# A change to a kernel

A Trainium2 kernel in raw Bass. Each change is traced through the code before it is run; then its result is given, and at the end why.

## The inputs

From the reference program:

~~~python
D_MODEL = 1024
BATCH = 1
SEQ = 256
DEPTH = 1
GRID_W = 64
CTX_LEN = 256
HGRN_HEADS = 8
HGRN_EXPAND = 128
HGRN_DIM = HGRN_HEADS * HGRN_EXPAND
HGRN_HEAD_V = HGRN_DIM // HGRN_HEADS
CONV_DIM = D_MODEL
CONV_WIDTH = 31
FFN_DIM = 2816
N_MOD = 9
IN_COLS = 5 * HGRN_DIM + 2 * CONV_DIM
EPS = 1e-6
kernel_name = "hybrid_hgrn2_conformer_dit_block"
_drawn_inputs = setup_inputs
def setup_inputs(seed: int = 0) -> dict:
    key = jax.random.key(seed)
    ks = jax.random.split(key, 32)
    nrm = lambda k, shape, s: jax.random.normal(k, shape, jnp.float32) * s
    D, L = D_MODEL, DEPTH
    lb_base = jnp.linspace(-1.0, 1.0, L + 1, dtype=jnp.float32)[:, None, None]
    return {
        "x": nrm(ks[0], (BATCH, SEQ, D), 1.0),
        "c": nrm(ks[1], (BATCH, D), 1.0),
        "ctx": nrm(ks[2], (BATCH, CTX_LEN, D), 1.0),
        "c_ctx": nrm(ks[3], (D,), 1.0),
        "w_ada": nrm(ks[4], (L, D, N_MOD * D), D ** -0.5),
        "b_ada": nrm(ks[5], (L, N_MOD * D), 0.02),
        "norm_ffn1": 1.0 + nrm(ks[6], (L, D), 0.05),
        "w_ffn1_up": nrm(ks[7], (L, D, 2 * FFN_DIM), D ** -0.5),
        "w_ffn1_down": nrm(ks[8], (L, FFN_DIM, D), FFN_DIM ** -0.5),
        "norm_mix": 1.0 + nrm(ks[9], (L, D), 0.05),
        "w_in": nrm(ks[10], (L, D, IN_COLS), D ** -0.5),
        "lb_logits": lb_base + nrm(ks[11], (L + 1, 2, HGRN_DIM), 0.1),
        "hgrn_norm": 1.0 + nrm(ks[12], (L, HGRN_HEAD_V), 0.05),
        "w_dw": nrm(ks[13], (L, CONV_WIDTH, CONV_DIM), CONV_WIDTH ** -0.5),
        "b_dw": nrm(ks[14], (L, CONV_DIM), 0.02),
        "conv_ln_g": 1.0 + nrm(ks[15], (L, CONV_DIM), 0.05),
        "conv_ln_b": nrm(ks[16], (L, CONV_DIM), 0.02),
        "w_proj_a": nrm(ks[17], (L, HGRN_DIM, D), HGRN_DIM ** -0.5),
        "w_proj_b": nrm(ks[18], (L, CONV_DIM, D), CONV_DIM ** -0.5),
        "w_gate": nrm(ks[19], (L, D, 2 * D), D ** -0.5),
        "b_gate": nrm(ks[20], (L, 2 * D), 0.02),
        "w_o": nrm(ks[21], (L, D, D), D ** -0.5),
        "norm_ffn2": 1.0 + nrm(ks[22], (L, D), 0.05),
        "w_ffn2_up": nrm(ks[23], (L, D, 2 * FFN_DIM), D ** -0.5),
        "w_ffn2_down": nrm(ks[24], (L, FFN_DIM, D), FFN_DIM ** -0.5),
        "final_norm": 1.0 + nrm(ks[25], (D,), 0.05),
    }
def setup_inputs(seed=0):
    import zlib
    import numpy as np
    out = dict(_drawn_inputs(seed))
    spreads = {}
    factors = {'ctx': 8.0,
     'c_ctx': 8.0,
     'norm_mix': 2.928,
     'hgrn_norm': 4.674,
     'b_dw': 8.0,
     'conv_ln_g': 16.849,
     'conv_ln_b': 42.33,
     'b_gate': 8.0,
     'norm_ffn2': 3.007}
    for name, (base, spread) in spreads.items():
        noise = np.random.default_rng([zlib.crc32(name.encode()), seed]).standard_normal(out[name].shape)
        drawn = base * np.exp(spread * noise) if base else spread * noise
        out[name] = __import__('jax').numpy.asarray(drawn.astype(out[name].dtype))
    for name, factor in factors.items():
        out[name] = (out[name] * factor).astype(out[name].dtype)
    return out
~~~

## The kernel

This version passes the check below. Parts that the changes do not touch are left out, as marked.

~~~python
from contextlib import ExitStack
import numpy as np
import concourse.bass as bass
from concourse import mybir
F32 = mybir.dt.float32
F32R = mybir.dt.float32r
U8 = mybir.dt.uint8
ACT = mybir.ActivationFunctionType
ALU = mybir.AluOpType
AX = mybir.AxisListType
P = 128
D = 1024
KC = D // P
T = 256
F = 2816
FC = F // P
# ... lines 17 to 20 left out
ADA = 72
# ... lines 22 to 25 left out
V_BADA, V_BGATE, V_LB, V_HN = 32, 104, 120, 152
V_BDW, V_LNG, V_LNB, V_END = 153, 161, 169, 177
UP1, DOWN1, GLU, VV, ZZ, QQ, GO, GA, PB, PA, WO, UP2, DOWN2, UNITS = (
    0, 44, 68, 84, 92, 108, 116, 124, 132, 148, 156, 164, 208, 232)
(G_UP1, G_DOWN1, G_GLU, G_V, G_Z, G_Q, G_GO, G_GA, G_PB, G_PA, G_WO, G_UP2, G_DOWN2) = (
    0, 22, 30, 38, 40, 56, 64, 72, 80, 88, 96, 104, 126)
DOWN_K = (8, 8, 6)
ADA_FIRST = 16
ADA_PE = 12
ADA_GROUPS = ADA_PE // 4
ADA_UP = 44
ADA_BOTH = 24
def down_units():
    for c in range(KC):
        k0 = 0
        for k in DOWN_K:
            yield c, k0, k
            k0 += k
def ada_beside(c):
    a = ADA_FIRST + ADA_UP + c + c // 2
    return range(a, a + 1 + c % 2)
def ahead(units, after):
# ... lines 48 to 53 stand in the diff
        def sem(name):
            return ctx.enter_context(nc.semaphore(name))
        base = (nc.sbuf_base + 31) // 32 * 32
        slab = ctx.enter_context(nc.sbuf_tensor("slab", [P, (nc.sbuf_usable_end - base) // 4 - 16], F32))
        def at(name, shape, offset, dt=F32):
            return nc.alloc_sbuf_tensor_at(name, [P, *shape], dt, offset=base + offset)
        KB = 1024
        h = at("h", [2, KC, T], 0)
        uh = at("uh", [2, KC, T], 16 * KB, F32R)
        ul = at("ul", [2, KC, T], 32 * KB, F32R)
# ... lines 64 to 66 left out
        M = 96 * KB
        junk0 = at("junk0", [D], M + 16 * KB)
# ... lines 69 to 72 left out
        t_first = at("t_first", [2, KC, T], M)
        act_h = at("act_h", [FC, 2, T], M, F32R)
        act_l = at("act_l", [FC, 2, T], M + 44 * KB, F32R)
# ... lines 76 to 104 left out
        ta = at("ta", [2, 512], M + 96 * KB)
        tb = at("tb", [2, 512], M + 100 * KB)
        ssq = at("ssq", [512], M + 104 * KB)
        rstd = at("rstd", [512], M + 106 * KB)
# ... lines 109 to 112 left out
        vecs = at("vecs", [V_END], S0)
        wdw = at("wdw", [TAPS, KC], S0 + 736)
        masks = at("masks", [7, P], S0 + 736, U8)
        mod = at("mod", [ADA, 2], S0 + 1760)
# ... lines 117 to 121 left out
        scale = at("scale", [3, KC, 2], S0 + 2976)
        half_gate = at("half_gate", [2, KC, 2], S0 + 3168)
        lbt = at("lbt", [6, 16], S0 + 3296)
        eps = at("eps", [1], S0 + 3680)
        ps = ctx.enter_context(nc.psum_tensor("ps", [P, 8, 512], F32))
# ... lines 127 to 134 left out
        unit_done = sem("unit_done")
# ... lines 136 to 139 left out
        dot_both, dot_made = sem("dot_both"), sem("dot_made")
        dots_read = sem("dots_read")
        c_row_in, c_row_made, csil_ps = sem("c_row_in"), sem("c_row_made"), sem("csil_ps")
        ada0_ps, mrow_made = sem("ada0_ps"), sem("mrow_made")
        bank_read = sem("bank_read")
        act_made = sem("act_made")
# ... lines 146 to 157 stand in the diff
        v_copied = sem("v_copied")
        turned, turned_read = sem("turned"), sem("turned_read")
        state_ps, state_made = sem("state_ps"), sem("state_made")
        ln_dve, ln_ps, ln_act = sem("ln_dve"), sem("ln_ps"), sem("ln_act")
        q_first = sem("q_first")
# ... lines 163 to 183 left out
        def bank(g):
            return 2 * (g % 2)
# ... lines 186 to 221 left out
        def _(sp):
            def load(n, src, k=8, i=0, per=0, shape=None):
# ... lines 224 to 228 left out
                sp.dma_start(dst, src).then_inc(raw_in[n % 4], 16)
            def load_first(g, half):
                k = slice(4 * half, 4 * half + 4)
                sp.dma_start(ada0[:, g, k], d["ada0"][:, g, k]).then_inc(ada0_in[2 * g + half], 16)
            def load_ada(a, src, i=0, per=0):
                if a >= 2:
                    sp.wait_ge(dot_made, a - 1 + per * i)
                sp.dma_start(ada_raw[:, a % 2], src).then_inc(ada_in[a % 2], 16)
# ... lines 237 to 254 stand in the diff
                load(UP1 + s, d["up1"][s])
            def one(t, at):
                return t[bass.ds(at, 1)].rearrange("o p k c -> (o p) k c")
            for a in (4, 5):
                load_ada(a, d["ada"][a])
            with sp.Fori(0, 10) as i:
                for s in (0, 2):
                    for e in (s, s + 1):
                        load(UP1 + 4 + e, one(d["up1"], 4 * i + (4 + e)), i=i, per=4)
                    for e in (s, s + 1):
                        load_ada(6 + e, d["ada"][bass.ds(4 * i + (6 + e), 1)].rearrange("o p n -> (o p) n"), i, 4)
# ... lines 266 to 306 left out
        def _(act):
            def hi(n, k=8, i=0, per=0):
                act.wait_ge(raw_in[n % 4], 16 * (n // 4 + 1) + 4 * per * i)
                if n >= 4:
                    act.wait_ge(unit_done, n - 3 + per * i)
                nc.scalar.activation(wh[:, n % 4, 0:k], raw[:, n % 4, 0:k], ACT.Copy).then_inc(hi_made, 1)
            def func(g, dst, src, f, i=0, per=0, unit=0, uper=0, sig=act_made, **kw):
                act.wait_ge(unit_done, unit + 1 + uper * i)
                if g >= 2:
                    act.wait_ge(bank_read, g - 1 + per * i)
                nc.scalar.activation(dst, src, f, **kw).then_inc(sig, 1)
            def square(which, halves, c):
                n = 8 * SUMS.index(which) + c
                if c >= 2:
                    act.wait_ge(ssq_made, n - 1)
                w = T * (halves.stop - halves.start)
                src = h[:, halves, c]
                dst = ta[:, c % 2, 2 * T - w:2 * T].rearrange("p (a t) -> p a t", t=T)
                nc.scalar.activation(dst, src, ACT.Square).then_inc(sq_made, 1)
            def root(which, a, b, bk=7):
# ... lines 327 to 337 stand in the diff
                nc.scalar.activation(mrow[0:2, g], ps[0:2, g % 2], ACT.Copy).then_inc(mrow_made, 1)
            nc.scalar.preload_act_table(ACT.Silu)
            act.wait_ge(c_row_in, 16)
            nc.scalar.activation(c_row[0:1], c_row[0:1], ACT.Silu).then_inc(c_row_made, 1)
            act.wait_ge(cvec_in, 32)
            nc.scalar.activation(csil[:], cvec[:], ACT.Silu).then_inc(csil_made, 1)
            nc.scalar.preload_act_table(ACT.Sqrt)
            act.wait_ge(ready, 2)
# ... lines 346 to 362 stand in the diff
                        hi(first + 2 * s + e + 2, i=i, per=per)
                    func(g0 + s, ta[:, s, 0:w], ps[:, 2 * s, 0:w], ACT.Silu, i, 2, first + 2 * s + 1, per)
# ... lines 365 to 391 stand in the diff
                act.wait_ge(unit_done, VV + 4 * c + 4)
                for b in (0, 1):
                    x = nc.scalar.activation(v[:, b, 512 * c:512 * c + 512], ps[:, (4 - 4 * c) + b], ACT.Copy)
                x.then_inc(act_made, 1)
            for j in range(16):
                hi(ZZ + j + 2)
                g = G_Z + j
                func(g, ta[:, j % 2], ps[:, bank(g)], ACT.Sigmoid, unit=ZZ + j)
            def state_copy(j):
                act.wait_ge(state_ps, j + 1)
                nc.scalar.activation(state[:, j], ps[:, 5, 0:2 * P].rearrange("p (a e) -> p a e", a=2), ACT.Copy,
                                     scale=-1.0).then_inc(state_made, 1)
            for j in range(8):
# ... lines 405 to 410 left out
                nc.scalar.activation(tb[:, j % 2], ps[:, 4], ACT.Copy).then_inc(turned_read, 1)
                if j:
                    state_copy(j - 1)
                if j == 3:
                    act.wait_ge(ln_dve, 3)
                    nc.scalar.activation(lnsq[:], hb[:], ACT.Square).then_inc(ln_act, 1)
                if j == 6:
                    act.wait_ge(ln_ps, 2)
                    nc.scalar.activation(rstd[:, T:2 * T], ps[:, 7, 0:T], ACT.Sqrt, scale=1.0 / D,
                                         bias=eps[:]).then_inc(ln_act, 1)
# ... lines 421 to 428 left out
            def keys(gr, level):
# ... lines 430 to 433 left out
                nc.scalar.activation(khat[:, gr].rearrange("p h t -> p (h t)").rearrange(
                    "p (n a m) -> p n a m", a=2, m=m), k_pairs(gr, m), ACT.Copy).then_inc(khat_made[gr], 1)
# ... lines 436 to 442 left out
            def z_act(c):
# ... lines 444 to 446 left out
                nc.scalar.activation(tb[:, c % 2, 0:T], hb[:, c], ACT.Sigmoid, scale=vecs[:, V_LNG + c:V_LNG + c + 1],
                                     bias=vecs[:, V_LNB + c:V_LNB + c + 1]).then_inc(zs_made, 1)
# ... lines 449 to 458 left out
            for j in range(8):
                hi(GA + j + 2)
                g = G_GA + j
                func(g, ta[:, j % 2, 0:T], ps[:, bank(g), 0:T], ACT.Sigmoid, unit=GA + j,
                     bias=vecs[:, V_BGATE + j:V_BGATE + j + 1])
# ... lines 464 to 466 left out
            def o_square(b):
# ... lines 468 to 470 left out
                nc.scalar.activation(osq[:].rearrange("p (a h) t -> p a (h t)", a=2), ps[:, 4 + 2 * b:6 + 2 * b],
                                     ACT.Square).then_inc(osq_made, 1)
            def o_root(b):
# ... lines 474 to 476 left out
                nc.scalar.activation(orms[:].rearrange("p (a h) t -> p a (h t)", a=2),
                                     ps[:, 6 - 2 * b:8 - 2 * b], ACT.Sqrt, scale=1.0 / P,
                                     bias=eps[:]).then_inc(orms_made, 1)
            def o_hi(b):
                act.wait_ge(of_made, b + 1)
                nc.scalar.activation(ozh[:, HG * b:HG * b + HG], onorm[:], ACT.Copy).then_inc(ozh_made, 1)
            tasks = {1: [(o_square, 0)], 2: [(o_root, 0)], 3: [(o_hi, 0), (o_square, 1)], 4: [(o_root, 1)],
                     5: [(o_hi, 1)]}
            for c in range(KC):
# ... lines 486 to 488 left out
                func(g, ta[:, c % 2, 0:T], ps[:, bank(g), 0:T], ACT.Sigmoid, unit=PB + 2 * c + 1,
                     bias=vecs[:, V_BGATE + 8 + c:V_BGATE + 9 + c])
# ... lines 491 to 494 left out
            for c in range(KC):
                hi(PA + c + 2)
                act.wait_ge(yf_made, c + 1)
                nc.scalar.activation(yh[:, c], tb[:, c % 2, 0:T], ACT.Copy).then_inc(yh_made, 1)
            nc.scalar.preload_act_table(ACT.Sqrt)
            for c in range(KC):
                hi(WO + c + 2)
                act.wait_ge(bank_read, G_WO + c + 1)
# ... lines 503 to 509 stand in the diff
            nc.scalar.preload_act_table(ACT.Sqrt)
            down_body(DOWN2, down_units(), [], G_DOWN2, 4, lat)
            root(4, T, 2 * T)
        @block.gpsimd
        def _(pool):
            nc.gpsimd.memset(ones[:], 1.0).then_inc(ready, 1)
            nc.gpsimd.memset(eps[:], EPS).then_inc(ready, 1)
            pool.wait_ge(unit_done, GLU)
            pool.wait_ge(dot_made, ADA - ADA_PE)
# ... lines 519 to 522 left out
            for n in range(*SPLIT_POOL):
                pool.wait_ge(hi_made, n + 1)
                nc.gpsimd.tensor_tensor(wl[:, n % 4], raw[:, n % 4], wh[:, n % 4].bitcast(F32),
                                        ALU.subtract).then_inc(lo_pool, 1)
# ... lines 527 to 530 left out
            for level in range(1, 8):
                m = 1 << (level - 1)
                for gr in range(2):
# ... lines 534 to 542 left out
                    nc.gpsimd.tensor_tensor(x, x, tk, ALU.mult).then_inc(k_up[gr], 1)
                    even, odd, dst = tot_halves(gr, m)
                    nc.gpsimd.tensor_tensor(dst, even, odd, ALU.mult).then_inc(tot_up[gr], 1)
        @block.vector
        def _(dve):
            links = [0]
            def link(ins):
                links[0] += 1
                ins.then_inc(chain, 1)
                dve.wait_ge(chain, links[0])
            def lo(n, k=8, i=0, per=0):
                dve.wait_ge(hi_made, n + 1 + per * i)
                nc.vector.tensor_tensor(wl[:, n % 4, 0:k], raw[:, n % 4, 0:k], wh[:, n % 4, 0:k].bitcast(F32),
                                        ALU.subtract).then_inc(lo_dve, 1)
# ... lines 557 to 565 left out
            def dot(a, slot, ways, i=0, per=0, terms=junk):
                dve.wait_ge(ada_in[a % 2], 16 * (a // 2 + 1) + 8 * per * i)
                if a:
                    dve.wait_ge(dot_made, a + per * i)
                src = ada_raw[:, a % 2]
                if ways == 2:
                    nc.vector.tensor_tensor_reduce(out=terms[:], in0=src, in1=csil_all[:, 0], scale=1.0, scalar=0.0,
                                                   op0=ALU.mult, op1=ALU.add,
                                                   accum_out=dots[:, slot, 0:1]).then_inc(dot_both, 1)
                    dve.wait_ge(dot_both, a + 1 + per * i)
                nc.vector.tensor_tensor_reduce(out=src, in0=src, in1=csil_all[:, 1], scale=1.0, scalar=0.0,
                                               op0=ALU.mult, op1=ALU.add,
                                               accum_out=dots[:, slot, 1:2]).then_inc(dot_made, 1)
            def add_bias(a, n, ways, i=0, per=0, k=0):
                dve.wait_ge(dot_made, a + n + per * i)
                if per:
                    to = mod[:, bass.ds(per * i + (ADA_PE + a), n), 2 - ways:2]
                    bias = vecs[:, bass.ds(per * i + (V_BADA + ADA_PE + a), n)]
                else:
                    to = mod[:, ADA_PE + a:ADA_PE + a + n, 2 - ways:2]
                    bias = vecs[:, V_BADA + ADA_PE + a:V_BADA + ADA_PE + a + n]
                nc.vector.tensor_tensor(to, dots[:, 0:n, 2 - ways:2], bias.unsqueeze(2).to_broadcast([P, n, ways]),
                                        ALU.add).then_inc(dots_read, 1)
                dve.wait_ge(dots_read, k + 1 + i)
            def add_squares(which, w, c):
                n = 8 * SUMS.index(which) + c
                a, b = 2 * T - w, 2 * T
                dve.wait_ge(sq_made, n + 1)
                if c:
                    dve.wait_ge(ssq_made, n)
                    nc.vector.tensor_tensor(ssq[:, a:b], ssq[:, a:b], ta[:, c % 2, a:b], ALU.add).then_inc(ssq_made, 1)
                else:
                    nc.vector.tensor_copy(ssq[:, a:b], ta[:, 0, a:b]).then_inc(ssq_made, 1)
            def invert(which, a, b):
# ... lines 600 to 659 stand in the diff
                        lo(first + 2 * s + e + 2, i=i, per=per)
                    g = g0 + s
                    dve.wait_ge(act_made, acts(g) + 2 * i)
                    nc.vector.tensor_tensor(tb[:, s, 0:w], ta[:, s, 0:w], ps[:, 2 * s + 1, 0:w],
                                            ALU.mult).then_inc(bank_read, 1)
                    dve.wait_ge(bank_read, g + 1 + 2 * i)
# ... lines 666 to 669 left out
                    f = tb[:, s, 0:w].unsqueeze(1)
                    nc.vector.tensor_copy(hj, f).then_inc(acth_made, 1)
                    dve.wait_ge(acth_made, j + 1 + 2 * i)
                    nc.vector.tensor_tensor(lj, f, hj.bitcast(F32), ALU.subtract).then_inc(actl_made, 1)
# ... lines 674 to 676 left out
            def dots_beside(a, k, ways, i=0, per=0):
                def after(s):
                    dot(a + 2 * s, 2 * s, ways, i, per)
                    dot(a + 2 * s + 1, 2 * s + 1, ways, i, per)
# ... lines 681 to 683 left out
            up_body(UP1, G_UP1, 0, 0, 0, 512, ah, al, 0, dots_beside(4, 1, 2))
            with dve.Fori(0, 5) as i:
                up_body(UP1 + 4, G_UP1 + 2, 2, i, 4, 512, ah, al, 0, dots_beside(8, 2, 2, i, 4))
            with dve.Fori(0, 5) as i:
# ... lines 688 to 713 stand in the diff
            down_body(DOWN1, down_units(), [8, 8], G_DOWN1, 0, 1, both)
# ... lines 715 to 723 stand in the diff
            invert(2, 0, T)
            dve.wait_ge(ready, 4)
            steps = [(c, tap) for c0 in range(0, KC, 2) for tap in range(TAPS) for c in (c0, c0 + 1)]
            done = [0]
            def convolve(count):
                for _ in range(count):
# ... lines 730 to 732 left out
                    src = glu[:, c, tap:tap + T]
                    w = wdw[:, tap, c:c + 1]
                    if tap == 0:
                        dve.wait_ge(bank_read, G_GLU + c + 1)
                        dve.wait_ge(ul_made, 16 + c + 1)
                        x = nc.vector.tensor_scalar(hb[:, c], src, w, col(V_BDW + c), ALU.mult, ALU.add)
                    else:
                        dve.wait_ge(conv_step, done[0] - 1)
                        x = nc.vector.scalar_tensor_tensor(hb[:, c], src, w, hb[:, c], ALU.mult, ALU.add)
                    x.then_inc(conv_step, 1)
                    done[0] += 1
            for c in range(KC):
# ... lines 745 to 756 stand in the diff
                convolve(V_STEPS[c])
                dve.wait_ge(act_made, acts(G_V + c))
                for b in (2, 3):
                    x = nc.vector.tensor_copy(v[:, b, 512 * c:512 * c + 512], ps[:, (4 - 4 * c) + b])
                x.then_inc(bank_read, 1)
            for j in range(16):
# ... lines 763 to 765 left out
                lb, oml = lbt[:, 4, j:j + 1], lbt[:, 5, j:j + 1]
                dve.wait_ge(act_made, acts(g))
                f = kdec[:, way, hd]
                nc.vector.tensor_scalar(f, ta[:, j % 2, 0:T], oml, lb, ALU.mult, ALU.add).then_inc(z_step, 1)
                fl = tot1[gr][:, 1 - way, hl]
                nc.vector.tensor_scalar(fl, ta[:, j % 2, T:2 * T], oml, lb, ALU.mult, ALU.add).then_inc(bank_read, 1)
                dve.wait_ge(z_step, 3 * j + 1)
                if way == 0:
                    dst, src = dec[:, 0, j % 2, T - 2::-1], f[:, T - 1:0:-1]
                else:
                    dst, src = dec[:, 1, j % 2, 1:T], f[:, 0:T - 1]
                nc.vector.tensor_tensor_scan(dst, src, src, 1.0, ALU.mult, ALU.bypass).then_inc(z_step, 1)
                dve.wait_ge(bank_read, g + 1)
                nc.vector.tensor_scalar(K[:, way, hd], fl, -1.0, 1.0, ALU.mult, ALU.add)
                dve.wait_ge(z_step, 3 * j + 2)
                nc.vector.scalar_tensor_tensor(f, f, -1.0, dec[:, way, j % 2], ALU.add, ALU.mult).then_inc(z_step, 1)
# ... lines 782 to 788 left out
            for j in range(8):
# ... lines 790 to 792 left out
                nc.vector.tensor_tensor(q[:, j], ps[:, bank(g), 0:T], ta[:, j % 2, 0:T], ALU.mult).then_inc(bank_read, 1)
                if j == 0:
                    nc.vector.tensor_reduce(ssq[:, 0:T], per_token, AX.X, ALU.add).then_inc(ln_dve, 1)
                if j == 2:
                    dve.wait_ge(ln_ps, 1)
                    nc.vector.tensor_scalar(rstd[:, 0:T], ps[:, 6, 0:T], 1.0 / D, None, ALU.mult).then_inc(ln_dve, 1)
                    dve.wait_ge(ln_dve, 2)
                    nc.vector.tensor_tensor(hb[:], hb[:], bcast(rstd[:, 0:T]), ALU.subtract).then_inc(ln_dve, 1)
                if j == 4:
                    dve.wait_ge(ln_act, 1)
                    nc.vector.tensor_reduce(ssq[:, T:2 * T], lnsq[:].rearrange("p c t -> p t c"), AX.X,
                                            ALU.add).then_inc(ln_dve, 1)
                if j == 6:
                    dve.wait_ge(ln_act, 2)
                    nc.vector.reciprocal(rstd[:, T:2 * T], rstd[:, T:2 * T]).then_inc(ln_dve, 1)
# ... lines 808 to 872 left out
            for j in range(8):
# ... lines 874 to 876 left out
                nc.vector.tensor_copy(ga[:, j], ta[:, j % 2, 0:T]).then_inc(bank_read, 1)
# ... lines 878 to 880 left out
            def o_dve(b):
# ... lines 882 to 886 left out
                nc.vector.scalar_tensor_tensor(onorm[:], onorm[:], col(V_HN), gout[:, HG * b:HG * b + HG],
                                               ALU.mult, ALU.mult).then_inc(of_made, 1)
            def o_lo(b):
                dve.wait_ge(ozh_made, b + 1)
                nc.vector.tensor_tensor(ozl[:, HG * b:HG * b + HG], onorm[:],
                                        ozh[:, HG * b:HG * b + HG].bitcast(F32), ALU.subtract).then_inc(ozl_made, 1)
            tasks = {2: (o_dve, 0), 3: (o_lo, 0), 4: (o_dve, 1), 5: (o_lo, 1)}
            for c in range(KC):
# ... lines 895 to 898 left out
                nc.vector.tensor_tensor(yb[:, c], ps[:, bank(g) + 1, 0:T], ta[:, c % 2, 0:T], ALU.mult).then_inc(bank_read, 1)
# ... lines 900 to 904 left out
            for c in range(KC):
                lo(PA + c + 2)
                g = G_PA + c
                dve.wait_ge(unit_done, PA + c + 1)
                nc.vector.tensor_tensor(tb[:, c % 2, 0:T], ps[:, bank(g), 0:T], ga[:, c], ALU.mult).then_inc(bank_read, 1)
                dve.wait_ge(bank_read, g + 1)
                nc.vector.tensor_tensor(tb[:, c % 2, 0:T], tb[:, c % 2, 0:T], yb[:, c], ALU.add).then_inc(yf_made, 1)
                dve.wait_ge(yh_made, c + 1)
                nc.vector.tensor_tensor(yl[:, c], tb[:, c % 2, 0:T], yh[:, c].bitcast(F32),
                                        ALU.subtract).then_inc(yl_made, 1)
            for c in range(KC):
                lo(WO + c + 2)
                g = G_WO + c
                dve.wait_ge(unit_done, WO + c + 1)
                nc.vector.scalar_tensor_tensor(h[:, 1, c], ps[:, bank(g), 0:T], mod[:, 40 + c, 1:2], h[:, 1, c],
                                               ALU.mult, ALU.add).then_inc(bank_read, 1)
                if c:
                    add_squares(3, T, c - 1)
            add_squares(3, T, KC - 1)
# ... lines 924 to 932 stand in the diff
            invert(4, T, 2 * T)
            for c in range(KC):
                nc.vector.scalar_tensor_tensor(h[:, 1, c], h[:, 1, c], col(V_NF + c), rstd[:, T:2 * T],
                                               ALU.mult, ALU.mult).then_inc(out_made, 1)
        @block.tensor
        def _(pe):
            def three(out, w_hi, w_lo, x_hi, x_lo, start, stop):
# ... lines 940 to 953 stand in the diff
            def out512(b):
                return ps[:, b].rearrange("p (a t) -> p a t", a=2)
# ... lines 956 to 962 stand in the diff
            pe.wait_ge(c_row_made, 1)
            for n in range(4):
                x = nc.tensor.matmul(ps[:, 4 + n], ones[0:1], c_row[0:1].rearrange("p x n -> p (x n)")[
                    :, 512 * n:512 * n + 512], start=True, stop=True)
            x.then_inc(csil_ps, 1)
            def columns(g):
                pe.wait_ge(mrow_made, g + 1)
                for e in range(4):
                    a = 4 * g + e
                    x = nc.tensor.matmul(ps[:, 2, 2 * a:2 * a + 2], mrow[0:2, g, P * e:P * e + P], ident0[0:2],
                                         start=True, stop=True)
                x.then_inc(ada0_done, 1)
            pe.wait_ge(cvec_in, 32)
            pe.wait_ge(csil_made, 1)
            for g in range(ADA_GROUPS):
                if g == 2:
                    pe.wait_ge(mrow_made, 1)
                for k in range(KC):
                    if k % 4 == 0:
# ... lines 982 to 991 stand in the diff
                    g = g0 + s
                    free(g, i, 2)
                    for e in range(2):
                        b = 2 * s + e
                        unit(first + b, out512(b) if w == 512 else ps[:, b, 0:w], xs, i=i, per=per,
                             need=need if b == 0 else None)
            up_body(UP1, G_UP1, 0, 0, 512, u_both, need=0)
            with pe.Fori(0, 10) as i:
                up_body(UP1 + 4, G_UP1 + 2, i, 4, 512, u_both)
            def down_body(first, units, g0, js, xs, view):
                for n, (c, k0, k) in enumerate(units, first):
                    if k0 == 0:
                        free(g0 + c)
# ... lines 1005 to 1018 stand in the diff
                pe.wait_ge(bank_read, G_GLU if c == 0 else G_V)
                for j in range(4):
                    n = VV + 4 * c + j
                    lo_wait(pe, n)
                    w_hi = wh[:, n % 4].rearrange("p k c -> p (k c)")
                    w_lo = wl[:, n % 4].rearrange("p k c -> p (k c)")
                    for e in range(2):
                        k = 2 * j + e
                        for b in range(4):
                            uhb = uh[:, b // 2, k, P * (b % 2):P * (b % 2) + P]
# ... lines 1029 to 1031 left out
                    x.then_inc(unit_done, 1)
            for j in range(16):
                g = G_Z + j
                if j < 2:
                    pe.wait_ge(bank_read, G_Z)
# ... lines 1037 to 1050 left out
            for j in range(8):
# ... lines 1052 to 1065 left out
                if j == 1:
                    pe.wait_ge(ln_dve, 1)
                    nc.tensor.matmul(ps[:, 6, 0:T], ones[:], ssq[:, 0:T], start=True, stop=True).then_inc(ln_ps, 1)
# ... lines 1069 to 1150 left out
            for c in range(KC):
                g = G_WO + c
                free(g)
                unit(WO + c, ps[:, bank(g), 0:T], lambda k: (yh[:, k], yl[:, k]), need=0 if c == 0 else None,
                     made=yl_made)
# ... lines 1156 to 1217 left out
~~~

## The check

Each version is built for the chip and then run in the instruction-level simulator with its race detector on. The run must end, and the outputs must be finite and agree with the reference within bounds. A version can fail by a data race, a semaphore race, a deadlock, NaN or inf, wrong values, a read of memory that it has not written, or a refusal by the build. The simulator fills memory that was never written with NaN and refuses most reads of bytes that still belong to an earlier tile.

## Change 1, to the kernel above

~~~diff
--- before.py
+++ after.py
@@ -48,6 +48,7 @@
     ks = [k for _, _, k in units] + after
     return ks[2:len(units) + 2]
 GLU_STEPS, V_STEPS, Z_STEPS = 5, (48, 32), 9
+MOD_FIRST = 2
 SPLIT_POOL = (VV, QQ)
 def layer(nc, d):
     with ExitStack() as ctx:
@@ -146,12 +147,15 @@
         acth_made, actl_made = sem("acth_made"), sem("actl_made")
         ready = sem("ready")
         csil_made = sem("csil_made")
-        exp_made = sem("exp_made")
+        logits_made, exp_made = sem("logits_made"), sem("exp_made")
         chain = sem("chain")
         sq_made, ssq_made = sem("sq_made"), sem("ssq_made")
         stat_made, rms_made, rstd_made = sem("stat_made"), sem("rms_made"), sem("rstd_made")
-        t_made, tf_made = sem("t_made"), sem("tf_made")
+        tf_made = sem("tf_made")
+        uf_act = sem("uf_act")
         uf_made, uh_made, ul_made = sem("uf_made"), sem("uh_made"), sem("ul_made")
+        lat_ps, lat_added = sem("lat_ps"), sem("lat_added")
+        con_square, con_ssq = sem("con_square"), sem("con_ssq")
         out_made = sem("out_made")
         conv_step = sem("conv_step")
         z_step = sem("z_step")
@@ -237,18 +241,18 @@
             sp.dma_start(c_row[0:1], d["c_rows"]).then_inc(c_row_in, 16)
             sp.dma_start(cvec[:], d["cvec"]).then_inc(cvec_in, 16)
             sp.dma_start(ident0[0:2], d["ident0"]).then_inc(cvec_in, 16)
-            load_first(0, 0)
-            load_ada(0, d["ada"][0])
-            load_ada(1, d["ada"][1])
-            load_first(0, 1)
             sp.dma_start(h[:, 0], d["ctx"]).then_inc(x_in, 16)
             sp.dma_start(h[:, 1], d["x"]).then_inc(x_in, 16)
+            load_first(0, 0)
+            load_first(0, 1)
+            load_ada(0, d["ada"][0])
             load_first(1, 0)
+            load_ada(1, d["ada"][1])
             load_first(1, 1)
+            load_first(2, 0)
             load_ada(2, d["ada"][2])
-            load_first(2, 0)
+            load_first(2, 1)
             load_ada(3, d["ada"][3])
-            load_first(2, 1)
             sp.dma_start(vecs[:], d["vecs"]).then_inc(small_in, 16)
             sp.dma_start(wdw[:], d["wdw"]).then_inc(small_in, 16)
             for s in range(4):
@@ -327,11 +331,15 @@
                 act.wait_ge(stat_made, which + 1)
                 nc.scalar.activation(rstd[:, a:b], ps[:, bk, a:b], ACT.Sqrt, scale=1.0 / D,
                                      bias=eps[:]).then_inc(rms_made, 1)
-            def u_hi(which, halves, c):
+            def u_hi(which, s, c, shift=0):
                 act.wait_ge(uf_made, 8 * which + c + 1)
-                w = T * (halves.stop - halves.start)
-                nc.scalar.activation(uh[:, halves, c], tb[:, c % 2, 2 * T - w:2 * T].rearrange(
-                    "p (a t) -> p a t", t=T), ACT.Copy).then_inc(uh_made, 1)
+                if which == 0:
+                    act.wait_ge(uf_act, c + 1)
+                    nc.scalar.activation(uh[:, :, c], tb[:, c % 2].rearrange("p (a t) -> p a t", t=T),
+                                         ACT.Copy).then_inc(uh_made, 1)
+                else:
+                    nc.scalar.activation(uh[:, s, c], tb[:, c % 2, T:2 * T], ACT.Identity,
+                                         bias=mod[:, 8 * shift + c, s:s + 1]).then_inc(uh_made, 1)
             both, con, lat = slice(0, 2), slice(0, 1), slice(1, 2)
             def rows(g):
                 act.wait_ge(ada0_ps, g + 1)
@@ -346,17 +354,23 @@
             act.wait_ge(x_in, 32)
             for c in range(KC):
                 square(0, both, c)
+            root(0, 0, 2 * T, 3)
             rows(0)
-            root(0, 0, 2 * T, 3)
             rows(1)
-            act.wait_ge(chain, 2)
-            nc.scalar.activation(lbt[:, 1:3], lbt[:, 1:3], ACT.Exp).then_inc(exp_made, 1)
+            nc.scalar.preload_act_table(ACT.Silu)
+            hi(UP1)
             rows(2)
-            hi(UP1)
             hi(UP1 + 1)
-            nc.scalar.preload_act_table(ACT.Silu)
-            for c in range(KC):
-                u_hi(0, both, c)
+            for c in range(KC):
+                if c == 0:
+                    act.wait_ge(chain, MOD_FIRST)
+                else:
+                    u_hi(0, None, c - 1)
+                if c >= 2:
+                    act.wait_ge(ul_made, c - 1)
+                nc.scalar.activation(tb[:, c % 2, 0:T], t_first[:, 0, c], ACT.Identity, scale=scale[:, 0, c, 0:1],
+                                     bias=mod[:, c, 0:1]).then_inc(uf_act, 1)
+            u_hi(0, None, KC - 1)
             def up_body(first, g0, i, per, w):
                 for s in range(2):
                     for e in range(2):
@@ -365,27 +379,36 @@
             up_body(UP1, G_UP1, 0, 0, 512)
             with act.Fori(0, 10) as i:
                 up_body(UP1 + 4, G_UP1 + 2, i, 4, 512)
+            act.wait_ge(logits_made, 1)
+            nc.scalar.activation(lbt[:, 1:3], lbt[:, 1:3], ACT.Exp).then_inc(exp_made, 1)
             nc.scalar.preload_act_table(ACT.Sqrt)
             def down_body(first, units, after, g0, which, halves):
                 units = list(units)
                 ks = ahead(units, after)
+                split = which == 1
                 for e, (c, k0, k) in enumerate(units):
+                    if split and e == len(units) - 1:
+                        act.wait_ge(lat_added, 1)
+                        square(which, lat, c)
                     if e < len(ks):
                         hi(first + e + 2, ks[e])
-                    if k0 + k == FC:
+                    if k0 + k == FC and not (split and c == KC - 1):
                         act.wait_ge(bank_read, g0 + c + 1)
                         square(which, halves, c)
             down_body(DOWN1, down_units(), [8, 8], G_DOWN1, 1, both)
-            root(1, T, 2 * T)
-            for c in range(KC):
-                u_hi(1, lat, c)
+            root(1, T, 2 * T, 1)
+            for c in range(KC):
+                u_hi(1, 1, c, 3)
+                if c == 3:
+                    act.wait_ge(bank_read, G_GLU)
+                    nc.scalar.activation(ta[:, 1, 0:T], h[:, 0, KC - 1], ACT.Square).then_inc(con_square, 1)
             root(2, 0, T, 5)
             for c in range(KC):
                 hi(GLU + 2 * c + 2)
                 hi(GLU + 2 * c + 3)
                 g = G_GLU + c
                 func(g, ta[:, c % 2, 0:T], ps[:, bank(g) + 1, 0:T], ACT.Sigmoid, unit=GLU + 2 * c + 1)
-                u_hi(2, con, c)
+                u_hi(2, 0, c, 3)
             for c in range(2):
                 for j in range(4):
                     hi(VV + 4 * c + j + 2)
@@ -503,7 +526,7 @@
                 square(3, lat, c)
             root(3, T, 2 * T)
             for c in range(KC):
-                u_hi(3, lat, c)
+                u_hi(3, 1, c, 6)
             nc.scalar.preload_act_table(ACT.Silu)
             with act.Fori(0, 11) as i:
                 up_body(UP2, G_UP2, i, 4, T)
@@ -600,60 +623,50 @@
                 dve.wait_ge(rms_made, which + 1)
                 nc.vector.reciprocal(rstd[:, a:b], rstd[:, a:b]).then_inc(rstd_made, 1)
                 dve.wait_ge(rstd_made, which + 1)
-            def affine(which, c, s, src, sc, shift):
-                return nc.vector.tensor_scalar(tb[:, c % 2, s * T:s * T + T] if which == 0 else tb[:, c % 2, T:2 * T],
-                                               src, scale[:, sc, c, s:s + 1], mod[:, 8 * shift + c, s:s + 1],
-                                               ALU.mult, ALU.add)
-            def u_lo(which, halves, c):
-                w = T * (halves.stop - halves.start)
+            def normed(which, s, c, sc):
+                if c >= 2:
+                    dve.wait_ge(ul_made, 8 * which + c - 1)
+                nc.vector.scalar_tensor_tensor(tb[:, c % 2, T:2 * T], h[:, s, c], scale[:, sc, c, s:s + 1],
+                                               rstd[:, s * T:s * T + T], ALU.mult, ALU.mult).then_inc(uf_made, 1)
+            def u_lo(which, s, c, shift):
                 dve.wait_ge(uh_made, 8 * which + c + 1)
-                nc.vector.tensor_tensor(ul[:, halves, c], tb[:, c % 2, 2 * T - w:2 * T].rearrange(
-                    "p (a t) -> p a t", t=T), uh[:, halves, c].bitcast(F32), ALU.subtract).then_inc(ul_made, 1)
-            def normed(which, s, c, sc, shift):
-                n = 8 * which + c
-                nc.vector.tensor_tensor(ta[:, c % 2, T:2 * T], h[:, s, c], rstd[:, s * T:s * T + T],
-                                        ALU.mult).then_inc(t_made, 1)
-                dve.wait_ge(t_made, n - 8 + 1)
-                affine(which, c, s, ta[:, c % 2, T:2 * T], sc, shift).then_inc(uf_made, 1)
+                nc.vector.scalar_tensor_tensor(ul[:, s, c], tb[:, c % 2, T:2 * T], mod[:, 8 * shift + c, s:s + 1],
+                                               uh[:, s, c].bitcast(F32), ALU.add, ALU.subtract).then_inc(ul_made, 1)
             both, con, lat = slice(0, 2), slice(0, 1), slice(1, 2)
-            dve.wait_ge(csil_ps, 1)
-            dot(0, 0, 2, terms=junk0)
-            dot(1, 1, 2, terms=junk0)
             for c in range(KC):
                 add_squares(0, 2 * T, c)
-            dot(2, 2, 2, terms=junk0)
             invert(0, 0, 2 * T)
             for c in range(KC):
                 nc.vector.tensor_tensor(t_first[:, :, c], h[:, :, c], rstd[:].rearrange("p (a t) -> p a t", t=T),
                                         ALU.mult).then_inc(tf_made, 1)
+                if c == 1:
+                    dve.wait_ge(csil_ps, 1)
+                if c in (1, 4):
+                    dot(c // 3, c // 3, 2, terms=junk0)
+            dot(2, 2, 2, terms=junk0)
+            lo(UP1)
+            dot(3, 3, 2, terms=junk0)
             dve.wait_ge(small_in, 32)
-            l0, l1 = vecs[:, V_LB:V_LB + 16], vecs[:, V_LB + 16:V_LB + 32]
-            link(nc.vector.tensor_tensor(lbt[:, 0], l0, l1, ALU.max))
-            nc.vector.tensor_tensor(lbt[:, 1], l0, lbt[:, 0], ALU.subtract)
-            link(nc.vector.tensor_tensor(lbt[:, 2], l1, lbt[:, 0], ALU.subtract))
-            lo(UP1)
-            lo(UP1 + 1)
-            dve.wait_ge(exp_made, 1)
-            link(nc.vector.tensor_tensor(lbt[:, 3], lbt[:, 1], lbt[:, 2], ALU.add))
-            link(nc.vector.reciprocal(lbt[:, 0], lbt[:, 3]))
-            link(nc.vector.tensor_tensor(lbt[:, 4], lbt[:, 1], lbt[:, 0], ALU.mult))
-            link(nc.vector.tensor_scalar(lbt[:, 5], lbt[:, 4], -1.0, 1.0, ALU.mult, ALU.add))
-            dot(3, 3, 2, terms=junk0)
             add_bias(0, 4, 2)
             dve.wait_ge(ada0_done, ADA_GROUPS)
             bias = vecs[:, V_BADA:V_BADA + ADA_PE].unsqueeze(2).to_broadcast([P, ADA_PE, 2])
             link(nc.vector.tensor_tensor(mod[:, 0:ADA_PE], ps[:, 2, 0:2 * ADA_PE].rearrange(
                 "p (a t) -> p a t", t=2), bias, ALU.add))
             gain(0, 1, V_N1)
+            assert links[0] == MOD_FIRST
             dve.wait_ge(tf_made, KC)
             for c in range(KC + 1):
                 if c < KC:
                     if c >= 2:
                         dve.wait_ge(ul_made, c - 1)
-                    affine(0, c, 0, t_first[:, 0, c], 0, 0)
-                    affine(0, c, 1, t_first[:, 1, c], 0, 0).then_inc(uf_made, 1)
+                    nc.vector.tensor_scalar(tb[:, c % 2, T:2 * T], t_first[:, 1, c], scale[:, 0, c, 1:2],
+                                            mod[:, c, 1:2], ALU.mult, ALU.add).then_inc(uf_made, 1)
                 if c:
-                    u_lo(0, both, c - 1)
+                    dve.wait_ge(uh_made, c)
+                    nc.vector.tensor_tensor(ul[:, :, c - 1], tb[:, (c - 1) % 2].rearrange("p (a t) -> p a t", t=T),
+                                            uh[:, :, c - 1].bitcast(F32), ALU.subtract).then_inc(ul_made, 1)
+                if c == 1:
+                    lo(UP1 + 1)
             def up_body(first, g0, j0, i, per, w, ah, al, js, after=None):
                 for s in range(2):
                     for e in range(2):
@@ -688,26 +701,46 @@
                 up_body(UP1 + 24, G_UP1 + 12, 12, i, 4, 512, ah, al, 0, dots_beside(28, 7, 1, i, 4))
             half(0, 2)
             gain(1, 4, V_NM)
+            l0, l1 = vecs[:, V_LB:V_LB + 16], vecs[:, V_LB + 16:V_LB + 32]
+            link(nc.vector.tensor_tensor(lbt[:, 0], l0, l1, ALU.max))
+            nc.vector.tensor_tensor(lbt[:, 1], l0, lbt[:, 0], ALU.subtract)
+            nc.vector.tensor_tensor(lbt[:, 2], l1, lbt[:, 0], ALU.subtract).then_inc(logits_made, 1)
+            dve.wait_ge(exp_made, 1)
+            link(nc.vector.tensor_tensor(lbt[:, 3], lbt[:, 1], lbt[:, 2], ALU.add))
+            link(nc.vector.reciprocal(lbt[:, 0], lbt[:, 3]))
+            link(nc.vector.tensor_tensor(lbt[:, 4], lbt[:, 1], lbt[:, 0], ALU.mult))
+            link(nc.vector.tensor_scalar(lbt[:, 5], lbt[:, 4], -1.0, 1.0, ALU.mult, ALU.add))
             def down_body(first, units, after, g0, gates, which, halves):
                 units = list(units)
                 w = T * (halves.stop - halves.start)
                 ks = ahead(units, after)
                 for e in range(len(units)):
+                    c, k0, k = units[e]
+                    if which == 1 and e == len(units) - 1:
+                        dve.wait_ge(lat_ps, 1)
+                        add_product(c, bank(g0 + c), gates, 1, 0).then_inc(lat_added, 1)
+                        add_squares(which, 2 * T, c - 1)
+                        add_squares(which, T, c)
+                        lo(first + e + 2, ks[e])
+                        return
                     if e < len(ks):
                         lo(first + e + 2, ks[e])
-                    c, k0, k = units[e]
+                    if which == 1 and e == len(units) - 2:
+                        for a in ada_beside(c):
+                            dot(a - ADA_PE, a - ADA_FIRST - ADA_UP, 1)
                     if k0 + k == FC:
                         down_epilogue(c, first + e, g0, gates, which, halves, w)
                         if g0 == G_DOWN1:
                             for a in ada_beside(c):
                                 dot(a - ADA_PE, a - ADA_FIRST - ADA_UP, 1)
                 add_squares(which, w, KC - 1)
+            def add_product(c, bk, gates, s, j):
+                return nc.vector.scalar_tensor_tensor(h[:, s, c], ps[:, bk, j * T:j * T + T],
+                                                      half_gate[:, gates, c, s:s + 1], h[:, s, c], ALU.mult, ALU.add)
             def down_epilogue(c, n, g0, gates, which, halves, w):
                 dve.wait_ge(unit_done, n + 1)
-                for j, s in enumerate(range(halves.start, halves.stop)):
-                    x = nc.vector.scalar_tensor_tensor(h[:, s, c], ps[:, bank(g0 + c), j * T:j * T + T],
-                                                       half_gate[:, gates, c, s:s + 1], h[:, s, c],
-                                                       ALU.mult, ALU.add)
+                for s in range(halves.start, halves.stop):
+                    x = add_product(c, bank(g0 + c), gates, s, s - halves.start)
                 x.then_inc(bank_read, 1)
                 if c:
                     add_squares(which, w, c - 1)
@@ -715,9 +748,15 @@
             invert(1, T, 2 * T)
             for c in range(KC + 1):
                 if c < KC:
-                    normed(1, 1, c, 1, 3)
+                    normed(1, 1, c, 1)
                 if c:
-                    u_lo(1, lat, c - 1)
+                    u_lo(1, 1, c - 1, 3)
+                if c == 3:
+                    dve.wait_ge(unit_done, GLU)
+                    add_product(KC - 1, bank(G_DOWN1 + KC - 1) + 1, 0, 0, 0).then_inc(bank_read, 1)
+                if c == 6:
+                    dve.wait_ge(con_square, 1)
+                    nc.vector.tensor_tensor(ssq[:, 0:T], ssq[:, 0:T], ta[:, 1, 0:T], ALU.add).then_inc(con_ssq, 1)
             add_bias(ADA_FIRST + ADA_UP - ADA_PE, ADA - ADA_FIRST - ADA_UP, 1, k=12)
             gain(2, 7, V_N2, 1)
             half(1, 8, 1)
@@ -745,12 +784,12 @@
                 if c < 7:
                     lo(GLU + 2 * c + 2)
                     lo(GLU + 2 * c + 3)
-                normed(2, 0, c, 1, 3)
+                normed(2, 0, c, 1)
                 g = G_GLU + c
                 dve.wait_ge(act_made, acts(g))
                 nc.vector.tensor_tensor(glu[:, c, PAD:PAD + T], ps[:, bank(g), 0:T], ta[:, c % 2, 0:T],
                                         ALU.mult).then_inc(bank_read, 1)
-                u_lo(2, con, c)
+                u_lo(2, 0, c, 3)
                 if c:
                     convolve(GLU_STEPS)
             for c in range(2):
@@ -924,9 +963,9 @@
             invert(3, T, 2 * T)
             for c in range(KC + 1):
                 if c < KC:
-                    normed(3, 1, c, 2, 6)
+                    normed(3, 1, c, 2)
                 if c:
-                    u_lo(3, lat, c - 1)
+                    u_lo(3, 1, c - 1, 6)
             with dve.Fori(0, 11) as i:
                 up_body(UP2, G_UP2, 0, i, 4, T, act2_h, act2_l, 22)
             down_body(DOWN2, down_units(), [], G_DOWN2, 1, 4, lat)
@@ -940,14 +979,16 @@
                 nc.tensor.matmul(out, w_hi, x_hi, start=start, stop=False)
                 nc.tensor.matmul(out, w_hi, x_lo, start=False, stop=False)
                 return nc.tensor.matmul(out, w_lo, x_hi, start=False, stop=stop)
-            def unit(n, out, xs, k0=0, k=8, start=True, stop=True, i=0, per=0, need=None, made=ul_made):
+            def unit(n, out, xs, k0=0, k=8, start=True, stop=True, i=0, per=0, need=None, made=ul_made,
+                     signal=unit_done):
                 lo_wait(pe, n, i, per)
                 for j in range(k):
                     if need is not None:
                         pe.wait_ge(made, need + j + 1)
                     x = three(out, wh[:, n % 4, j], wl[:, n % 4, j], *xs(k0 + j),
                               start=start and j == 0, stop=stop and j == k - 1)
-                x.then_inc(unit_done, 1)
+                if signal is not None:
+                    x.then_inc(signal, 1)
             def free(g, i=0, per=0):
                 if g >= 2:
                     pe.wait_ge(bank_read, g - 1 + per * i)
@@ -956,7 +997,9 @@
             u_both = lambda k: (uh[:, :, k], ul[:, :, k])
             u_lat = lambda k: (uh[:, 1, k], ul[:, 1, k])
             def statistics(which, a, b, bk=7):
-                if which != 2:
+                if which == 2:
+                    pe.wait_ge(con_ssq, 1)
+                else:
                     pe.wait_ge(ssq_made, 8 * SUMS.index(which) + 8)
                 nc.tensor.matmul(ps[:, bk, a:b], ones[:], ssq[:, a:b], start=True, stop=True).then_inc(stat_made, 1)
             pe.wait_ge(ready, 1)
@@ -982,10 +1025,10 @@
                         pe.wait_ge(ada0_in[2 * g + k // 4], 16)
                     x = nc.tensor.matmul(ps[0:2, g % 2], csil[:, k], ada0[:, g, k], start=(k == 0), stop=(k == KC - 1))
                 x.then_inc(ada0_ps, 1)
-                if g == 1:
+                if g == 0:
                     statistics(0, 0, 2 * T, 3)
-                    columns(0)
-            columns(1)
+                else:
+                    columns(g - 1)
             columns(2)
             def up_body(first, g0, i, per, w, xs, need=None):
                 for s in range(2):
@@ -1005,14 +1048,23 @@
                     if c == 0:
                         pe.wait_ge(actl_made, js + k0 + k)
                     unit(n, view(bank(g0 + c)), xs, k0, k, start=(k0 == 0), stop=(k0 + k == FC))
-            down_body(DOWN1, down_units(), G_DOWN1, 0, lambda k: (act_h[:, k], act_l[:, k]), out512)
-            pe.wait_ge(dot_made, ADA - ADA_PE)
-            statistics(1, T, 2 * T)
-            statistics(2, 0, T, 5)
+            units = list(down_units())
+            down_body(DOWN1, units[:-3], G_DOWN1, 0, lambda k: (act_h[:, k], act_l[:, k]), out512)
+            bk = bank(G_DOWN1 + KC - 1)
+            free(G_DOWN1 + KC - 1)
+            for s in (1, 0):
+                for n, (c, k0, k) in enumerate(units[-3:], GLU - 3):
+                    if s == 0 and n == GLU - 1:
+                        statistics(1, T, 2 * T, 1)
+                    unit(n, ps[:, bk + 1 - s, 0:T], lambda j: (act_h[:, j, s], act_l[:, j, s]), k0, k,
+                         start=(k0 == 0), stop=(k0 + k == FC), signal=unit_done if s == 0 else lat_ps if n == GLU - 1 else None)
             for c in range(KC):
                 g = G_GLU + c
                 free(g)
                 unit(GLU + 2 * c, ps[:, bank(g), 0:T], u_lat, need=8 if c == 0 else None)
+                if c == 0:
+                    pe.wait_ge(dot_made, ADA - ADA_PE)
+                    statistics(2, 0, T, 5)
                 unit(GLU + 2 * c + 1, ps[:, bank(g) + 1, 0:T], u_lat)
             pe.wait_ge(ul_made, 24)
             for c in range(2):
~~~

### Trace

1. Hunks in order:
- MOD_FIRST=2 added.
- Semaphores logits_made, uf_act, lat_ps, lat_added, con_square and con_ssq added; t_made dropped.
- SP: h loads come first, and ada0 halves and ada rows 0–3 are interleaved anew.
- ACT u_hi: which 0 copies tb; the others use Identity with mod as bias.
- ACT start: root(0) precedes rows(0), hi(UP1) precedes rows(2), and ACT makes the context half of tb from t_first.
- ACT: Exp moves after UP1. Down1's last square is split, root(1) reads bank 1, and con_square writes ta[1,0:T].
- DVE: normed and u_lo are fused forms; dots are reordered; lbt work moves after UP1; Down1's tail is split; the context add and ssq add sit in the lat loop.
- PE: unit gets `signal`; statistics(0) follows g=0; columns shift; Down1's last column runs as two halves in banks 2 and 3; statistics(1) uses bank 1, and statistics(2) follows unit 68.

2. Does the new start deadlock? SP's first wait is load_ada(2), for dot_made 1. DVE adds squares, then invert(0) waits rms_made 1. PE g=0 needs ada0_in[0] and [1], already issued, then ssq_made 8 for statistics(0). ACT root(0) follows. DVE then does dot(0) at c=1 and dot(1) at c=4 (c//3 = 0, 1). SP passes load_ada(2), first(2,1), and load_ada(3) at dot_made 2, then the vecs and UP1 loads. hi(UP1) waits rows(1), which needs ada0_ps 2; PE g=1 needs only ada0_in[2] and [3]. PE then does columns(0) with mrow_made 1, and g=2. rows(2) gets ada0_ps 3. lo(UP1) and dot(3) have their inputs. No cycle.

3. Banks at the start: g=2 rewrites bank 0 after `pe.wait_ge(mrow_made, 1)`. Statistics use bank 3, columns bank 2, and the csil broadcast banks 4–7. UP1's first unit writes bank 0 after ul_made 1, behind ACT's rows(2) through uh_made. Bank 2 is read by DVE before ul_made 1. Clean.

4. Which write does chain>=2 prove to ACT? The first link is the mod add into mod[0:12]; gain(0,1,V_N1) makes scale[0]. The body of gain is left out. `assert links[0] == MOD_FIRST` demands that it link exactly once; the printed lines give no reason against that. t_first was finished by earlier DVE instructions.

5. tb in the which-0 loop, c=0: ACT writes tb[0,0:T] (uf_act 1) and DVE tb[0,T:2T] (uf_made 1). u_hi(0) waits both. c=2: both engines wait ul_made 1 before rewriting slot 0. c=7: both wait ul_made 6. ACT's u_hi(7) waits uf_act 8. DVE's lo(UP1+1) at c=1 needs hi_made 2, issued before ACT's loop. act_h overlies t_first, but its first write follows units that needed all ul_made.

6. Fused normed: does dropping t_made lose a WAR wait? The new wait is ul_made 8*which+c-1: for which=1, c=2 it is 9, meaning u_lo(0) is done; for c=7 it is 14. Slots 0 and 1 at c<2 follow invert waits, and for which=2 also add_bias waits. The RAW tb to u_lo passes through uf_made and uh_made. The arithmetic is h*scale*rstd, then +mod on ACT, and (tb+mod)-uh on DVE: the same sum. Operands are SBUF with [P,1] scalars. mod[24+c] and mod[48+c] were completed by DVE before uf_made. The Trainium skill's ScalarE page gives func(scale*in+bias), so Identity with bias is right.

7. Exp: logits_made comes after both subtractions, and exp_made gates the rest. ACT reaches that wait after the UP1 loop, whose hi calls already made units 44 and 45. DVE finishes its UP1 work without ACT's later instructions. The printed lbt users are in Z. Closed.

8. Down1's tail: units 65, 66, 67 form column 7, g=29, bank(29)=2. s=1 writes bank 2 (`bk + 1 - s`) and s=0 writes bank 3. free(29) waits bank_read 28. DVE add_product reads bank 2, j=0 for lat, and bank 3 for context. Both match. act_h[:, j, s] is evaluated inside unit, so s is current.

9. Can weight slots be overwritten between passes? The s=1 pass signals nothing for 65 and 66, and lat_ps at 67. hi(69) reuses slot 1 and waits unit_done 66, which only the s=0 pass of unit 65 supplies. hi(68) waits 65, unit 64. The s=1 pass needs lo(67), made at e=21. No need for lo(69) before unit 69. Good.

10. The cycle around lat_ps: DVE e=22 does lo(68) and dots 58 and 59, then at e=23 waits lat_ps. PE gets there with no wait on DVE work behind that wait. DVE adds, ACT squares c=7 (ssq_made 14 from add_squares(5)), DVE adds c=6 (sq_made 15) and c=7 (16). PE, after s=0 units 65 and 66, waits ssq_made 16, which arrives. lo(69) waits hi(69), which needs unit_done 66, given before statistics. SP's ada loads in Down1 are left out; dots 58/59 move ahead of lo(69), and the printed lines show no load blocking them.

11. Bank 1 for statistics(1), columns 256–511: ACT root reads it. The next PE write there is unit 69. Unit 68 needs ul_made 9..16, behind invert(1) and so behind root(1). No collision. DVE's csil reads of banks 4–7 end before statistics(2) writes bank 5, via dot_made 60.

12. The context part: at c=3 DVE waits unit_done 68 and raises bank_read to 30. ACT waits 30 after u_hi(3); DVE's u_lo(2) needed only u_hi(2), earlier. ta[1,0:T] is next written by func(31), which needs unit 71, behind PE's con_ssq wait. ssq[0:T] has c=0..6 plus 7. Statistics(1) reads only T:2T, disjoint from the con add. free(31) waits bank_read 30, so bank 2/3 reuse follows both reads; the lat read of bank 2 precedes it on DVE.

13. Counts afterwards: sq_made and ssq_made are 16, so which=3 starts at n=16; ul_made is 24 after GLU; bank_read is 30 at G_GLU; stat_made is in order 1, 2, 3. unit_done rises once per n. All constants still agree.

14. Weighing: no fault emerges. The riskiest new access is the second pass over wh slots 1–3 in column 7, closed by `act.wait_ge(unit_done, n - 3 + per * i)` with signals only on s=0. Residual risk lies in gain's link count and the unseen SP order. A pass is forecast.

Verdict before the run: it passes the check (chance of passing: 85 in 100).

### Result

The version passed the check.

## Why change 1 passed

A near version failed with a data race:

~~~text
PsumBankConflict: PSUM bank conflict (core 0): DVE READ(ps) and the earlier PE WRITE(ps) both use PSUM bank 2, partitions 0-31, and nothing orders them: the earlier instruction is PE instruction #1673 and engine DVE is only synchronized with PE instructions through #1625.
Prior Instruction I-4640 :  PE Matmult out=[dt.float32@ps_set+1024:[[4096, 128], [1, 256]]] in=[dt.float32r@act_h_61_set+7680:[[11264, 128], [1, 256]], dt.float32r@wl_54_set+2944:[[4096, 128], [1, 128]]] start_tensor_calc=False stop_tensor_calc=False tile_size=(128, 128) tile_position=(0, 0)  update:S[unit_done]++1
[cut]
~~~

From that version to this one:

~~~diff
--- before.py
+++ after.py
@@ -719,5 +719,5 @@
                     if which == 1 and e == len(units) - 1:
                         dve.wait_ge(lat_ps, 1)
-                        add_product(c, g0, gates, 1).then_inc(lat_added, 1)
+                        add_product(c, bank(g0 + c), gates, 1, 0).then_inc(lat_added, 1)
                         add_squares(which, 2 * T, c - 1)
                         add_squares(which, T, c)
@@ -735,11 +735,11 @@
                                 dot(a - ADA_PE, a - ADA_FIRST - ADA_UP, 1)
                 add_squares(which, w, KC - 1)
-            def add_product(c, g0, gates, s, j=1):
-                return nc.vector.scalar_tensor_tensor(h[:, s, c], ps[:, bank(g0 + c), j * T:j * T + T],
+            def add_product(c, bk, gates, s, j):
+                return nc.vector.scalar_tensor_tensor(h[:, s, c], ps[:, bk, j * T:j * T + T],
                                                       half_gate[:, gates, c, s:s + 1], h[:, s, c], ALU.mult, ALU.add)
             def down_epilogue(c, n, g0, gates, which, halves, w):
                 dve.wait_ge(unit_done, n + 1)
                 for s in range(halves.start, halves.stop):
-                    x = add_product(c, g0, gates, s, s - halves.start)
+                    x = add_product(c, bank(g0 + c), gates, s, s - halves.start)
                 x.then_inc(bank_read, 1)
                 if c:
@@ -754,5 +754,5 @@
                 if c == 3:
                     dve.wait_ge(unit_done, GLU)
-                    add_product(KC - 1, G_DOWN1, 0, 0, 0).then_inc(bank_read, 1)
+                    add_product(KC - 1, bank(G_DOWN1 + KC - 1) + 1, 0, 0, 0).then_inc(bank_read, 1)
                 if c == 6:
                     dve.wait_ge(con_square, 1)
@@ -1057,5 +1057,5 @@
                     if s == 0 and n == GLU - 1:
                         statistics(1, T, 2 * T, 1)
-                    unit(n, ps[:, bk, s * T:s * T + T], lambda j: (act_h[:, j, s], act_l[:, j, s]), k0, k,
+                    unit(n, ps[:, bk + 1 - s, 0:T], lambda j: (act_h[:, j, s], act_l[:, j, s]), k0, k,
                          start=(k0 == 0), stop=(k0 + k == FC), signal=unit_done if s == 0 else lat_ps if n == GLU - 1 else None)
             for c in range(KC):
~~~

The place that could most easily have broken is Down1's column 7. After `dve.wait_ge(lat_ps, 1)`, DVE reads the s=1 sum while PE may still be running the s=0 pass over units 65 to 67. `lat_ps` covers only the first pass. What keeps them apart is `ps[:, bk + 1 - s, 0:T]`: s=1 lands in bank 2 and s=0 in bank 3. DVE reads the matching banks, with `bank(g0 + c)` and with `bank(G_DOWN1 + KC - 1) + 1`.

The near version used `ps[:, bk, s * T:s * T + T]`, two column ranges of one bank. Its message names PE's write at `ps_set+1024` (bank 2, columns 0 to 255) from `act_h_61_set+7680` (15*512, so k=15, s=0) and `wl_54_set+2944` (slot 2, j=7). That is the last matmul of unit 66 in the s=0 pass. DVE was ordered only through #1625. The 48 matmuls up to #1673 are units 65 and 66 at 24 each, so #1625 is the matmul that raised `lat_ps`. The DVE read is likely the `add_product` behind that wait.

The rule comes from the Trainium skill's PSUM page and the message: two engines on one bank and quadrant need an order, even at disjoint columns. On a chip it would raise `PSUM_COLLISION` if the two accesses overlap in time (not run).

The trace in hindsight. The forecast was right. Step 8 decided it: it placed s=1 in bank 2 and s=0 in bank 3 and matched both reads. It tested only that addresses agree; it did not ask whether DVE's read after `lat_ps` overlaps PE's second pass. Step 12 covered later bank reuse only, and step 14 ranked the weight slots as riskiest, whereas the near version broke on the bank. Step 4 rested on the left-out body of `gain`, and step 10 on left-out SP loads in Down1; the pass settles both doubts, in the simulator. The bank split itself was readable from the printed lines.

To carry over. When a change lets one engine read a finished partial result from PSUM while TensorE goes on with a second group, check that the two use different banks (or quadrants); disjoint columns of one bank are not enough without a wait.
